# A change to a kernel

A Trainium2 kernel in Tile. Each change is traced through the code before it is run; then its result is given, and at the end why.

## The inputs

From the reference program:

~~~python
D_MODEL = 1024
BATCH = 1
SEQ = 256
DEPTH = 2
N_A = DEPTH // 2
N_B = DEPTH - N_A
CONV_W = 3
N_HEADS = 8
HEAD_DIM = D_MODEL // N_HEADS
BLOCK = 256
TOPK = 3
Q_CHUNK = 32
ROT_DIM = HEAD_DIM // 4
ROPE_THETA = 500000.0
MEM_LEN = 256
MEM_HEADS = 4
MEM_HEAD_DIM = D_MODEL // MEM_HEADS
D_FF = ((8 * D_MODEL + 3 * 256 - 1) // (3 * 256)) * 256
EPS = 1e-6
kernel_name = "yoco_shortconv_moba_hybrid"
_drawn_inputs = setup_inputs
def setup_inputs(seed: int = 0) -> dict:
    key = jax.random.key(seed)
    ks = jax.random.split(key, 24)
    f32 = jnp.float32
    def w(k, shape, fan_in):
        return jax.random.normal(k, shape, f32) * (fan_in ** -0.5)
    def gain(k, shape):
        return 1.0 + 0.02 * jax.random.normal(k, shape, f32)
    x = jax.random.normal(ks[0], (BATCH, SEQ, D_MODEL), f32)
    mem = jax.random.normal(ks[1], (BATCH, MEM_LEN, D_MODEL), f32)
    offset = jax.random.randint(ks[2], (BATCH, 1), 0, 8192, dtype=jnp.int32)
    positions = offset + jnp.arange(SEQ, dtype=jnp.int32)[None, :]
    return {
        "x": x,
        "mem": mem,
        "positions": positions,
        "norm_mix": gain(ks[3], (DEPTH, D_MODEL)),
        "norm_mem": gain(ks[4], (DEPTH, D_MODEL)),
        "norm_memkv": gain(ks[5], (DEPTH, D_MODEL)),
        "norm_ffn": gain(ks[6], (DEPTH, D_MODEL)),
        "norm_final": gain(ks[7], (D_MODEL,)),
        "conv_w_in": w(ks[8], (N_A, D_MODEL, 3 * D_MODEL), D_MODEL),
        "conv_w": w(ks[9], (N_A, CONV_W, D_MODEL), CONV_W),
        "conv_w_out": w(ks[10], (N_A, D_MODEL, D_MODEL), D_MODEL),
        "kv_norm": gain(ks[11], (D_MODEL,)),
        "w_kv": w(ks[12], (D_MODEL, 2 * D_MODEL), D_MODEL),
        "moba_w_q": w(ks[13], (N_B, D_MODEL, D_MODEL), D_MODEL),
        "moba_w_o": w(ks[14], (N_B, D_MODEL, D_MODEL), D_MODEL),
        "mem_w_q": w(ks[15], (DEPTH, D_MODEL, D_MODEL), D_MODEL),
        "mem_w_kv": w(ks[16], (DEPTH, D_MODEL, 2 * D_MODEL), D_MODEL),
        "mem_w_o": w(ks[17], (DEPTH, D_MODEL, D_MODEL), D_MODEL),
        "ffn_w_gu": w(ks[18], (DEPTH, D_MODEL, 2 * D_FF), D_MODEL),
        "ffn_w_down": w(ks[19], (DEPTH, D_FF, D_MODEL), D_FF),
    }
def setup_inputs(seed=0):
    import zlib
    import numpy as np
    out = dict(_drawn_inputs(seed))
    spreads = {}
    factors = {'norm_mem': 8.0, 'norm_memkv': 8.0, 'norm_ffn': 3.506, 'norm_final': 2.867, 'kv_norm': 8.0}
    for name, (base, spread) in spreads.items():
        noise = np.random.default_rng([zlib.crc32(name.encode()), seed]).standard_normal(out[name].shape)
        drawn = base * np.exp(spread * noise) if base else spread * noise
        out[name] = __import__('jax').numpy.asarray(drawn.astype(out[name].dtype))
    for name, factor in factors.items():
        out[name] = (out[name] * factor).astype(out[name].dtype)
    return out
~~~

## The kernel

This version passes the check below. Parts that the changes do not touch are left out, as marked.

~~~python
import math
from contextlib import ExitStack
import numpy as np
import concourse.bass as bass
import concourse.tile as tile
from concourse import mybir
from concourse._compat import with_exitstack
from concourse.masks import make_identity
F32 = mybir.dt.float32
F32R = mybir.dt.float32r
BF16 = mybir.dt.bfloat16
I32 = mybir.dt.int32
AF = mybir.ActivationFunctionType
OP = mybir.AluOpType
AX = mybir.AxisListType
P = 128
D = 1024
KD = D // P
T = 256
NH = 8
MH = 4
ROT = 32
HR = ROT // 2
DFF = 2816
NP = DFF // 256
EPS = 1e-6
MASKED = -1e30
LAG = 3
ROW_PAIRS = 2
RAWS = 5
WBUFS = 10
HALVES = 8
PAIRS = 4
SLACK = 100
COLD = 4700
HOLD = 300
AMPLE = 4
BANKWISE = 5
class Clock:
    COST = {"act": (50, 0.875), "dve": (67, 1.04), "pool": (460, 0.0)}
    def __init__(self):
        self.free = dict(pe=1300.0, act=0.0, dve=0.0, pool=0.0, dma=0.0)
        self.writes = {}
        self.last = 0.0
        self.table = None
    @property
    def now(self):
        return self.free["pe"]
    @staticmethod
    def span(ap):
        if ap.space == bass.MemoryType.PSUM:
            return ap.tensor.name, 0, 0
        return ap.tensor.name, ap.offset, ap.offset + sum(st * (n - 1) for st, n in ap.ap[1:])
    def ready(self, ap):
        name, a, b = self.span(ap)
        return max((t for c, d, t in self.writes.get(name, ()) if c <= b and a <= d), default=0.0)
    def note(self, engine, ns, outs, ins, latency=140):
        if engine == "pe" and self.now < COLD:
            ns *= 2
        start = max([self.free[engine]] + [self.ready(i) for i in ins])
        self.free[engine] = start + ns
        self.last = start + ns + latency
        for o in outs:
            name, a, b = self.span(o)
            kept = [w for w in self.writes.get(name, ()) if not (a <= w[0] and w[1] <= b)]
            self.writes[name] = kept + [(a, b, self.last)]
class Timed:
    def __init__(self, clock, name, engine):
        self.clock, self.name, self.engine = clock, name, engine
    def __getattr__(self, op):
        call = getattr(self.engine, op)
        def issue(out, *args, **kw):
            extra = [kw[k] for k in ("accum_out",) if kw.get(k) is not None]
            ins = [a for a in list(args) + list(kw.values()) if isinstance(a, bass.AP)]
            fixed, each = self.clock.COST[self.name]
            aps = sum(math.prod(a.shape[1:]) == 1 for a in ins)
            wide = max([math.prod(a.shape[1:]) for a in [out] + ins])
            for func in args:
                if func in (AF.Exp, AF.Silu, AF.Sin) and func != self.clock.table:
                    self.clock.table = func
                    fixed += 1280
            self.clock.note(self.name, fixed + each * wide + 80 * aps, [out] + extra,
                            [a for a in ins if not any(a is e for e in extra)])
            return call(out, *args, **kw)
        return issue
class Side:
    def __init__(self, clock, **free):
        self.clock = clock
        self.open = []
        self.free = free
        self.feed = None
    def start(self, gen):
        item = [0.0, gen, False, False, False]
        self.open.append(item)
        self.step(item, self.clock.last)
        return item
    def step(self, item, last=0.0):
# ... lines 98 to 100 left out
        try:
            self.clock.last = last
            pause = next(item[1])
            item[0] = self.clock.last if pause is None else self.clock.now + pause
            item[4] = pause == 0
        except StopIteration:
# ... lines 107 to 109 left out
    def poll(self):
        for item in sorted(self.open, key=lambda i: i[0]):
            if not item[2] and item[0] <= self.clock.now:
                self.step(item)
        soon = any(self.clock.now <= i[0] <= self.clock.now + HOLD for i in self.open)
        self.feed.pump(soon)
    def others(self, item=None):
        for other in list(self.open):
            if other is not item and not other[2]:
                self.step(other)
    def finish(self, item):
        while not item[2]:
            self.step(item)
            if not item[2] and item[4]:
                self.others(item)
    def hold(self, kind):
        while not self.free[kind]:
            yield 0
        self.free[kind] -= 1
    def grab(self, kind):
        while not self.free[kind]:
            self.others()
        self.free[kind] -= 1
    def give(self, kind):
        self.free[kind] += 1
class Feed:
    def __init__(self, clock, items, load, high, low):
        self.clock, self.items, self.load, self.high, self.low = clock, items, load, high, low
        self.loaded = self.highs = self.lows = self.taken = self.freed = 0
        self.raw, self.ready = {}, {}
        self.hooks = {}
        self.limit = 5
    def load_to(self, n):
        while self.loaded < min(n, self.limit, len(self.items)):
            for hook in self.hooks.pop(self.loaded, ()):
                hook()
            self.raw[self.loaded] = self.load(self.items[self.loaded])
            self.loaded += 1
    def next_high(self):
        n = self.highs
        assert n - self.freed < WBUFS
        self.clock.free["act"] = max(self.clock.free["act"], self.clock.now)
        self.load_to(n + 1)
        self.ready[n] = self.high(self.items[n], self.raw[n])
        self.highs += 1
    def next_low(self):
        n = self.lows
        self.low(self.items[n], self.raw.pop(n), *self.ready[n])
        self.lows += 1
        self.load_to(self.lows + RAWS)
    def pump(self, soon):
        if soon and self.lows - self.taken >= AMPLE:
            return
        now, free = self.clock.now, self.clock.free
        n = self.lows
        if n < self.highs and free["dve"] <= now + SLACK and self.clock.ready(self.ready[n][0]) <= now + SLACK:
            self.next_low()
        n = self.highs
        if n < self.loaded and n - self.freed < WBUFS and free["act"] <= now + SLACK:
            if self.clock.ready(self.raw[n]) <= now + SLACK:
                self.next_high()
    def split_next(self):
        self.next_high()
        self.next_low()
    def take(self, name):
        n = self.taken
        assert self.items[n]["name"] == name, (name, self.items[n]["name"])
        self.taken += 1
        while self.highs <= n:
            self.next_high()
        while self.lows <= n:
            self.next_low()
        return self.ready.pop(n)
    def free(self, n=1):
        self.freed += n
class Act:
    def __init__(self, side, units):
        self.side, self.units, self.jobs = side, units, {}
    def parts(self, k, c=slice(None)):
        return [self.units[k // 4][:, k % 4, r, c] for r in range(2)]
    def need(self, k, halves=(0, 1)):
        for h in halves:
            for key in ((h, k // 4), (h, ("head", k // 2))):
                for job in self.jobs.pop(key, ()):
                    self.side.finish(job)
    def add_job(self, h, g, job):
        self.jobs.setdefault((h, g), []).append(job)
@with_exitstack
def yoco_kernel(
    ctx: ExitStack,
    tc: tile.TileContext,
    x, mem, positions, norm_mix, norm_mem, norm_memkv, norm_ffn, norm_final,
    conv_w_in, conv_w, conv_w_out, kv_norm, w_kv, moba_w_q, moba_w_o,
    mem_w_q, mem_w_kv, mem_w_o, ffn_w_gu, ffn_w_down, out,
):
    nc = tc.nc
    inv_freq = [float(np.float32(500000.0 ** (-2.0 * i / ROT))) for i in range(HR)]
    const = ctx.enter_context(tc.tile_pool(name="const", bufs=1))
    raws = ctx.enter_context(tc.tile_pool(name="raws", bufs=RAWS))
    wts = ctx.enter_context(tc.tile_pool(name="wts", bufs=WBUFS))
    acts = ctx.enter_context(tc.tile_pool(name="acts", bufs=8))
    halves = ctx.enter_context(tc.tile_pool(name="halves", bufs=HALVES))
    gains = ctx.enter_context(tc.tile_pool(name="gains", bufs=1))
    small = ctx.enter_context(tc.tile_pool(name="small", bufs=4))
    pairs = ctx.enter_context(tc.tile_pool(name="pairs", bufs=PAIRS))
    feat = ctx.enter_context(tc.tile_pool(name="feat", bufs=2))
    ps_acc = ctx.enter_context(tc.tile_pool(name="ps_acc", bufs=4, space=bass.MemoryType.PSUM))
    ps_gu = ctx.enter_context(tc.tile_pool(name="ps_gu", bufs=2, space=bass.MemoryType.PSUM))
    ps_tp = ctx.enter_context(tc.tile_pool(name="ps_tp", bufs=2, space=bass.MemoryType.PSUM))
    ctx.enter_context(tc.manual_schedule())
    clock = Clock()
    vector, scalar, pool = (Timed(clock, n, e) for n, e in
                            (("dve", nc.vector), ("act", nc.scalar), ("pool", nc.gpsimd)))
    side = Side(clock, tp=2, gu=2, half=HALVES, pair=PAIRS)
    def acc_tile(name):
        return ps_acc.tile([P, 512], F32, tag="acc", name=name)
    def gu_tile(name):
        return ps_gu.tile([P, 2, T], F32, tag="gu", name=name)
    def tp_tile(name):
        return ps_tp.tile([P, 4, P], F32, tag="tp", name=name)
    def half_tile(name, shape=(P, 512)):
        side.grab("half")
        return held_half(name, shape)
    def held_half(name, shape=(P, 512)):
        return halves.tile(list(shape), F32, tag="half", name=name)
    def new_act(name):
        return Act(side, [acts.tile([P, 4, 2, T], F32R, tag="unit", name=f"{name}_{g}") for g in range(2)])
    def unit_f32(name, shape):
        return acts.tile(shape, F32, tag="unit", name=name)
    def tok(h):
        return slice(h * P, (h + 1) * P)
    def bank(b):
        return slice(b * 512, (b + 1) * 512)
    def mm(o, l, r, start, stop, ns):
        nc.tensor.matmul(o, l, r, start=start, stop=stop)
        clock.note("pe", ns, [o], [l, r], 200)
    def transpose(o, i):
        nc.tensor.transpose(o, i, ident[:i.shape[0], :i.shape[0]])
        clock.note("pe", 109, [o], [i], 200)
    def mm3(o, a, b, start, stop):
        ns = 0.4167 * math.prod(b[0].shape[1:]) + 2
        mm(o, a[0], b[1], start, False, ns)
        side.poll()
        mm(o, a[1], b[0], False, False, ns)
        side.poll()
        mm(o, a[0], b[0], False, stop, ns)
    def load(dst, src):
        nc.sync.dma_start(dst, src)
        clock.free["dma"] = max(clock.free["dma"], clock.now + 1100)
        clock.note("dma", 1.43 * math.prod(dst.shape[1:]), [dst], [], 900)
    def row_plan(name, w, c0, gain=None, pieces=1):
        return [dict(name=f"{name}_{k}", src=w[k * P:(k + 1) * P, c0:c0 + D], a=1, b=D,
                     gain=None if gain is None else (gain, k), pieces=pieces if k < 2 else 1) for k in range(KD)]
    def col_plan(name, w, c0):
        return [dict(name=f"{name}_{g}", src=w[g * 512:(g + 1) * 512, c0:c0 + T], a=4, b=T, gain=None, pieces=1)
                for g in range(2)]
    def load_chunk(it):
        raw = raws.tile([P, it["a"], it["b"]], F32, tag="raw", name=f"raw_{it['name']}")
        src = it["src"].rearrange("(a p) n -> p a n", p=P)
        n = it["b"] // it["pieces"]
        for i in range(it["pieces"]):
            load(raw[:, :, i * n:(i + 1) * n], src[:, :, i * n:(i + 1) * n])
        return raw
    def split(hi, lo, src):
        scalar.copy(hi, src)
        vector.tensor_sub(lo, src, hi)
    def chunk_pieces(it):
        n = it["b"] // it["pieces"]
        return [slice(i * n, (i + 1) * n) for i in range(it["pieces"])]
    def split_high(it, raw):
        hi = wts.tile([P, it["a"], it["b"]], F32R, tag="hi", name=f"hi_{it['name']}")
        lo = wts.tile([P, it["a"], it["b"]], F32R, tag="lo", name=f"lo_{it['name']}")
        for c in chunk_pieces(it):
            if it["gain"] is None:
                scalar.copy(hi[:, :, c], raw[:, :, c])
            else:
                scalar.activation(hi[:, :, c], raw[:, :, c], AF.Copy, scale=gain_col(*it["gain"]))
        return hi, lo
    def split_low(it, raw, hi, lo):
        for c in chunk_pieces(it):
            if it["gain"] is None:
                vector.tensor_sub(lo[:, :, c], raw[:, :, c], hi[:, :, c])
            else:
                vector.scalar_tensor_tensor(lo[:, :, c], raw[:, :, c], gain_col(*it["gain"]), hi[:, :, c],
                                            op0=OP.mult, op1=OP.subtract)
    def ffn_steps():
        steps, n = [], 0
        for jp in range(NP):
            steps.append(("gu", jp))
            while jp >= ROW_PAIRS and n < min(jp - 2, NP - LAG):
                steps.append(("down", n))
                n += 1
        return steps, list(range(n, NP))
    def ffn_plan(l):
        steps, last = ffn_steps()
        plan = []
        for kind, jp in steps + [("down", jp) for jp in last]:
            if kind == "gu":
                plan += col_plan(f"wg{l}_{jp}", ffn_w_gu[l], jp * T)
                plan += col_plan(f"wu{l}_{jp}", ffn_w_gu[l], DFF + jp * T)
            else:
                for k in (2 * jp, 2 * jp + 1):
                    plan.append(dict(name=f"wd{l}_{k}", src=ffn_w_down[l][k * P:(k + 1) * P, :], a=1, b=D,
                                     gain=None, pieces=1))
        return plan
    def q_plan(l):
        return [it for jp in range(4) for it in col_plan(f"mq{l}_{jp}", mem_w_q[l], jp * T)]
# ... lines 317 to 325 left out
    plan += q_plan(1) + row_plan("mo1", mem_w_o[1], 0) + ffn_plan(1)
    feed = side.feed = Feed(clock, plan, load_chunk, split_high, split_low)
    def mm_rows(acc, act, k, h, w, b, start, stop):
        act.need(k, (h,))
        mm3(acc, act.parts(k, tok(h)), [r[:, 0, bank(b)] for r in w], start, stop)
        side.poll()
    def mm_cols(acc, act, w, j):
        for k in range(KD):
            act.need(k)
            x_both = act.units[k // 4][:, k % 4].rearrange("p r t -> p (r t)")
            hi, lo = (r[:, k % 4, j * P:(j + 1) * P] for r in w[k // 4])
            mm(acc.rearrange("p r t -> p (r t)"), hi, x_both, k == 0, False, 0.4167 * 2 * T + 2)
            side.poll()
            mm(acc[:, 0, :], lo, act.parts(k)[0], False, k == KD - 1, 0.4167 * T + 2)
            side.poll()
    def col_sum(acc, t):
        scalar.copy(t, acc[:, 1, :])
        yield
        vector.tensor_add(t, t, acc[:, 0, :])
        yield
    STRAIGHT = [(0, k, b) for k in range(KD) for b in range(2)] + \
        [(1, k, b) for k in range(BANKWISE) for b in range(2)] + \
        [(1, k, b) for b in range(2) for k in range(BANKWISE, KD)]
    LATE = [(0, k, b) for k in range(6) for b in range(2)] + [(1, k, b) for k in range(2) for b in range(2)] + \
# ... lines 350 to 352 left out
    def proj_rows(act, name, done, order=STRAIGHT):
        chunks, accs = {}, {}
        for h, k, b in order:
            if (h, b) not in accs:
                accs[h, b] = acc_tile(f"acc_{name}_{h}_{b}")
            if k not in chunks:
                chunks[k] = feed.take(f"{name}_{k}")
            if h == 1 and b == 1:
                feed.free()
            mm_rows(accs[h, b], act, k, h, chunks[k], b, k == 0, k == KD - 1)
            if k == KD - 1:
                done(h, b, accs[h, b])
# ... lines 365 to 381 left out
    def split_steps(hi, lo, pt, kind="tp"):
        scalar.copy(hi, pt)
        yield
        vector.tensor_sub(lo, pt, hi)
        side.give(kind)
        yield
    def square_half(src, ss, b):
        junk = small.tile([P, 512], BF16, tag="junk", name="junk", bufs=2)
        scalar.activation(junk[:, :src.shape[1]], src, AF.Square, accum_out=ss[:, b:b + 1])
    def rstd_from(ss, rs):
        part = small.tile([P, 1], F32, tag="msp", name="msp")
        vector.tensor_scalar(part, ss[:, 0:1], 1.0 / D, EPS, op0=OP.mult, op1=OP.add)
        ms = small.tile([P, 1], F32, tag="ms", name="ms")
        vector.tensor_scalar(ms, ss[:, 1:2], 1.0 / D, part, op0=OP.mult, op1=OP.add)
        pool.tensor_tensor(rs, ms, neg_half, op=OP.pow)
    def load_gain(vec, name):
        g = gains.tile([P, D], F32, tag="gain", name=name)
        load(g, bass.AP(tensor=vec.tensor, offset=vec.offset, ap=[[0, P], [1, D]]))
        return g
    def keep(dst, acc, scale, b):
        if b == 0:
            scalar.activation(dst, acc, AF.Copy, scale=scale)
        else:
            vector.tensor_scalar(dst, acc, scale, None, op0=OP.mult)
    ident = const.tile([P, P], F32, name="ident")
    make_identity(nc, ident)
    neg_half = const.tile([P, 1], F32, name="neg_half")
    nc.gpsimd.memset(neg_half, -0.5)
    ones = const.tile([P, P], F32, name="ones")
    nc.gpsimd.memset(ones, 1.0)
    m_rs = const.tile([P, 2], F32, name="m_rs")
    m_rsb = const.tile([P, T], F32, name="m_rsb")
    g_cols = const.tile([P, 2, 7 * KD], F32, name="g_cols")
    GAINS = {"memkv0": (0, 0), "memkv1": (0, 1), "mem0": (1, 0), "mem1": (1, 1), "kv": (1, 2), "mix1": (1, 3)}
    def gain_col(name, k):
        t, i = GAINS[name]
        return g_cols[:, t, i * KD + k:i * KD + k + 1]
    def load_mem(h):
        ms = []
        for b in range(2):
            m = half_tile(f"m_{h}_{b}")
            load(m, mem[0, tok(h), bank(b)])
            ms.append(m)
        return ms
    def load_rows(n, vecs, name):
        r = half_tile(name)
        at = 0
        for v in vecs:
            v = v.rearrange("a (j p) -> (a j) p", p=P) if len(v.shape) == 2 else v.rearrange("(j p) -> j p", p=P)
            nc.sync.dma_start(r[at:at + v.shape[0], :P], v)
            at += v.shape[0]
        return r[:at, :P]
    m0, m1 = [None, None], [None, None]
    def load_start(b):
        for h, m in enumerate((m0, m1)):
            m[b] = half_tile(f"m_{h}_{b}")
            load(m[b], mem[0, tok(h), bank(b)])
    load_start(0)
    g_rows0 = load_rows(16, [norm_memkv], "g_rows0")
    mT0 = new_act("mT0")
    feed.load_to(2)
    load_start(1)
    feed.load_to(RAWS)
    warm = acc_tile("warm")
    def warm_up(n):
        for _ in range(n):
            transpose(warm[:, :P], ident)
    warm_up(10)
    def cols_from_rows(t, rows):
        pt = tp_tile("pt_g")
        transpose(pt[:, 0, :rows.shape[0]], rows)
        vector.tensor_copy(g_cols[:, t, :rows.shape[0]], pt[:, 0, :rows.shape[0]])
    def start_transpose(i):
        h, g = divmod(i, 2)
        pt = tp_tile("pt_m")
        for j in range(4):
            transpose(pt[:, j, :], (m0, m1)[h][g][:, j * P:(j + 1) * P])
        return pt
    def start_split(i, pt):
        h, g = divmod(i, 2)
        u = mT0.units[g]
        split(u[:, :, 0, tok(h)], u[:, :, 1, tok(h)], pt)
    pt0 = start_transpose(0)
    cols_ps = acc_tile("cols_ps")
    transpose(cols_ps[:, :16], g_rows0)
    side.give("half")
    vector.tensor_copy(g_cols[:, 0, :16], cols_ps[:, :16])
    start_split(0, pt0)
    start_split(2, start_transpose(2))
    feed.split_next()
    warm_up(6)
    def turn_rest():
        for i in (1, 3):
            while clock.ready(m0[1] if i == 1 else m1[1]) > clock.now:
                yield 100
            yield from turn_parts((m0, m1)[i // 2][1], mT0, i // 2, 1)
    rest_job = side.start(turn_rest())
    for h in range(2):
        mT0.add_job(h, 1, rest_job)
    def mem_rstd(ms, h):
        ss = small.tile([P, 2], F32, tag="ss", name="ss")
        for b in range(2):
            square_half(ms[b], ss, b)
        yield
        rstd_from(ss, m_rs[:, h:h + 1])
    def start_rstd():
        yield 9000
        yield from mem_rstd(m0, 0)
        yield
        yield from mem_rstd(m1, 1)
        side.finish(rest_job)
        for _ in range(4):
            side.give("half")
        yield 3000
        yield from side.hold("tp")
        pb = tp_tile("pb_rs")
        for h in range(2):
            diag = small.tile([P, P], F32, tag="diag", name="diag", bufs=1)
            vector.tensor_scalar(diag, ident, m_rs[:, h:h + 1], None, op0=OP.mult)
            yield
            mm(pb[:, h, :], ones, diag, True, True, 218)
            yield
        vector.tensor_copy(m_rsb, pb[:, :2, :].rearrange("p a b -> p (a b)"))
        side.give("tp")
    rstd_job = side.start(start_rstd())
    def mem_keys(name, mT, wait, ready=None):
        kT = Act(side, [])
        accs = [acc_tile(f"acc_{name}_{b}") for b in range(4)]
        def bank_done(b):
            yield wait[b]
            yield from side.hold("half")
            k_sb = held_half("k_sb", (P, 2, T))
            vector.tensor_mul(k_sb, accs[b].rearrange("p (a t) -> p a t", a=2),
                                 m_rsb[:, None, :].to_broadcast([P, 2, T]))
            yield
            u, j0 = kT.units[b // 2], 2 * (b % 2)
            scalar.copy(u[:, j0:j0 + 2, 0, :], k_sb)
            yield
            vector.tensor_sub(u[:, j0:j0 + 2, 1, :], k_sb, u[:, j0:j0 + 2, 0, :])
            side.give("half")
        def step(k, w, j, passes=((0, 0), (0, 1), (1, 0))):
            acc = accs[j // 2][:, (j % 2) * T:(j % 2 + 1) * T]
            mT.need(k)
            x = mT.parts(k)
            for a, b in passes:
                mm(acc, w[a][:, 0, j * P:(j + 1) * P], x[b], k == a == b == 0 and j % 2 == 0,
                   k == KD - 1 and a == 1 and j % 2 == 1, 0.4167 * T + 2)
                side.poll()
        for k in range(KD - 2):
            w = feed.take(f"{name}_{k}")
            if k == 0:
                for j0 in (0, 4):
                    for one in ((0, 0), (0, 1), (1, 0)):
                        for j in range(j0, j0 + 4):
                            step(k, w, j, (one,))
                feed.free()
                continue
            for j in range(KD):
                if j == KD - 1:
                    feed.free()
                step(k, w, j)
        ws = [feed.take(f"{name}_{k}") for k in (KD - 2, KD - 1)]
        for b in range(4):
            for i in range(2):
                for j in (2 * b, 2 * b + 1):
                    step(KD - 2 + i, ws[i], j)
            if ready is not None:
                side.finish(ready)
            if b % 2 == 0:
                kT.units.append(acts.tile([P, 4, 2, T], F32R, tag="unit", name=f"{name}_u{b // 2}"))
            kT.add_job(b % 2, b // 2, side.start(bank_done(b)))
        feed.free(2)
        return kT
    def mem_values(name, mT):
        vs = [acts.tile([P, 2, D], F32R, tag="unit", name=f"{name}_{h}") for h in range(2)]
        def keep_parts(h, b, acc):
            hi, lo = (vs[h][:, r, bank(b)] for r in range(2))
            scalar.activation(hi, acc, AF.Copy, scale=m_rs[:, h:h + 1])
            yield
            vector.scalar_tensor_tensor(lo, acc, m_rs[:, h:h + 1], hi, op0=OP.mult, op1=OP.subtract)
        jobs = []
        proj_rows(mT, name, lambda h, b, acc: jobs.append(side.start(keep_parts(h, b, acc))))
        return vs, jobs
    x_sb = const.tile([P, 2, D], F32, name="x_sb")
    stats, rstd = {}, {}
    def squares(h, b):
        if b == 0:
            stats[h] = small.tile([P, 2], F32, tag="ss", name="ss")
        square_half(x_sb[:, h, bank(b)], stats[h], b)
        if b == 1:
            yield
            rstd[h] = small.tile([P, 1], F32, tag="rs", name="rs")
            rstd_from(stats[h], rstd[h])
            yield
    class Plain:
        def __init__(self, name, gain=None):
            self.act = None
            self.name, self.gain = name, gain
        def fill(self, h, b):
            if self.act is None:
                self.act = new_act(self.name)
            def run():
                yield
                yield from turn_parts(x_sb[:, h, bank(b)], self.act, h, b, self.gain)
                yield from squares(h, b)
            self.act.add_job(h, b, side.start(run()))
    class Normed:
        def __init__(self, name, vec):
            self.act = None
            self.name, self.vec = name, vec
        def load_gain(self):
            self.gain = load_gain(self.vec, f"g_{self.name}")
        def fill(self, h, b):
            if self.act is None:
                self.act = new_act(self.name)
            if b == 0:
                self.first = side.start(self.square_first(h))
            else:
                job = side.start(self.run(h, self.first))
                for g in range(2):
                    self.act.add_job(h, g, job)
        def square_first(self, h):
            yield
            yield from squares(h, 0)
        def run(self, h, first):
            yield
            side.finish(first)
            yield from squares(h, 1)
            hns = []
            for g in range(2):
                yield from side.hold("half")
                hn = held_half("hn")
                vector.scalar_tensor_tensor(hn, x_sb[:, h, bank(g)], rstd[h], self.gain[:, bank(g)],
                                               op0=OP.mult, op1=OP.mult)
                hns.append(hn)
            yield
            for g in range(2):
                yield from turn_parts(hns[g], self.act, h, g)
                side.give("half")
    def residual(into):
        def done(h, b, acc):
            xs = x_sb[:, h, bank(b)]
            vector.tensor_add(xs, xs, acc)
            into.fill(h, b)
        return done
    in_mix = Normed("mix0", norm_mix[0])
    cs = const.tile([P, 2, 2, ROT], F32, name="cs")
    causal = const.tile([P, P], F32, name="causal")
    cw = const.tile([P, 3 * KD], F32, name="cw")
    def tables():
        nc.gpsimd.memset(causal, 0.0)
        nc.gpsimd.affine_select(out=causal, in_=causal, compare_op=OP.is_ge, fill=MASKED, base=0,
                                pattern=[[-1, P]], channel_multiplier=1)
        freq = const.tile([P, HR], F32, name="freq")
        for i in range(HR):
            nc.gpsimd.memset(freq[:, i:i + 1], inv_freq[i])
        g_rows1 = load_rows(32, [norm_mem, kv_norm, norm_mix[1]], "g_rows1")
        cw_rows = load_rows(3 * KD, [conv_w[0]], "cw_rows")
        pos_i = const.tile([P, 2], I32, name="pos_i")
        with nc.allow_non_contiguous_dma(reason="256 positions"):
            nc.sync.dma_start(pos_i, positions[0].rearrange("(h p) -> p h", p=P))
        yield 12000
        yield from side.hold("tp")
        pt = tp_tile("pt_c")
        transpose(pt[:, 0, :32], g_rows1)
        transpose(pt[:, 1, :3 * KD], cw_rows)
        side.give("half")
        side.give("half")
        yield
        vector.tensor_copy(g_cols[:, 1, :32], pt[:, 0, :32])
        vector.tensor_copy(cw, pt[:, 1, :3 * KD])
        side.give("tp")
        yield 25000
        pos_f = const.tile([P, 2], F32, name="pos_f")
        vector.tensor_copy(pos_f, pos_i)
        ang = const.tile([P, 2, HR], F32, name="ang")
        for h in range(2):
            vector.tensor_scalar(ang[:, h, :], freq, pos_f[:, h:h + 1], None, op0=OP.mult)
        turns = const.tile([P, 2, HR], F32, name="turns")
        magic = 1.5 * 2.0 ** 23
        vector.tensor_scalar(turns, ang, 1.0 / (2.0 * math.pi), magic, op0=OP.mult, op1=OP.add)
        yield
        vector.tensor_scalar(turns, turns, magic, None, op0=OP.subtract)
        rest = 2.0 * math.pi
        for bits in (5, 16, 24, 60):
            part = math.floor(rest * 2.0 ** bits) / 2.0 ** bits
            rest -= part
            vector.scalar_tensor_tensor(ang, turns, -part, ang, op0=OP.mult, op1=OP.add)
            yield
        lim = 3.1415925
        vector.tensor_scalar(ang, ang, lim, -lim, op0=OP.min, op1=OP.max)
        yield
        cosang = const.tile([P, 2, HR], F32, name="cosang")
        vector.scalar_tensor_tensor(cosang, ang, -1.0, ang, op0=OP.mult, op1=OP.max)
        vector.tensor_scalar(cosang, cosang, -1.0, math.pi / 2, op0=OP.mult, op1=OP.add)
        yield
        for i in range(2):
            scalar.activation(cs[:, :, 1, i * HR:(i + 1) * HR], ang, AF.Sin)
            scalar.activation(cs[:, :, 0, i * HR:(i + 1) * HR], cosang, AF.Sin)
        yield
    def start_x():
        in_mix.load_gain()
        for h in range(2):
            for b in range(2):
                load(x_sb[:, h, bank(b)], x[0, tok(h), bank(b)])
        def norm_x():
            while clock.ready(x_sb[:, 0, bank(0)]) > clock.now:
                yield 200
            for h in range(2):
                for b in range(2):
                    in_mix.fill(h, b)
                    yield 500
        x_job.append(side.start(norm_x()))
    x_job = []
    feed.hooks[5] = [start_x]
    feed.hooks[12] = [lambda: side.start(tables())]
    feed.limit = len(plan)
    feed.load_to(feed.lows + RAWS)
    memk0 = mem_keys("memk0", mT0, (1, 3000, 6000, 9000), rstd_job)
    def short_conv(act, into):
        yT = new_act("yT")
        def gate_sum(acc, c):
            yield from col_sum(acc, c)
            side.give("gu")
        def conv(j, acc, pieces, jobs):
            z, u = pieces
            yield from col_sum(acc, u)
            side.give("gu")
            side.finish(jobs[0])
            vector.tensor_mul(z, z, u)
            yield
            y = u
            scalar.activation(y, z, AF.Copy, scale=cw[:, 2 * KD + j:2 * KD + j + 1])
            yield
            for i in (1, 2):
                tap = cw[:, (2 - i) * KD + j:(2 - i) * KD + j + 1]
                vector.scalar_tensor_tensor(y[:, i:], z[:, :T - i], tap, y[:, i:], op0=OP.mult, op1=OP.add)
            yield
        def out_gate(j, acc, pieces, jobs):
            b = feat.tile([P, T], F32, tag="f2", name="b_sb")
            yield from col_sum(acc, b)
            side.finish(jobs[1])
            y = pieces[1]
            vector.tensor_mul(y, y, b)
            yield
            u = yT.units[j // 4]
            scalar.copy(u[:, j % 4, 0, :], y)
            yield
            vector.tensor_sub(u[:, j % 4, 1, :], y, u[:, j % 4, 0, :])
            yield
        for jp in range(4):
            wc, wu, wb = ([feed.take(f"{name}_{jp}_{g}") for g in range(2)] for name in ("wc", "wu", "wb"))
            for jj in range(2):
                j = 2 * jp + jj
                pieces = [feat.tile([P, T], F32, tag=f"f{i}", name=f"conv{i}") for i in range(2)]
                jobs = []
                for i, w in enumerate((wc, wu)):
                    side.grab("gu")
                    cu = gu_tile("cu")
                    mm_cols(cu, act, w, jj)
                    if jj:
                        feed.free(2)
                    jobs.append(side.start(gate_sum(cu, pieces[i]) if i == 0 else conv(j, cu, pieces, jobs)))
                pb = acc_tile("pb").rearrange("p (r t) -> p r t", r=2)
                mm_cols(pb, act, wb, jj)
                if jj:
                    feed.free(2)
                job = side.start(out_gate(j, pb, pieces, jobs))
                for h in range(2):
                    yT.add_job(h, j // 4, job)
        proj_rows(yT, "cout", residual(into))
    def softmax(s, p, scale, minus):
        mx = small.tile([P, 2], F32, tag="mx", name="mx")
        vector.tensor_reduce(mx, s, axis=AX.X, op=OP.max)
        nb = small.tile([P, 2], F32, tag="nb", name="nb")
        if isinstance(minus, float):
# ... lines 758 to 761 left out
        sums = small.tile([P, 2], F32, tag="sums", name="sums")
# ... lines 763 to 768 left out
        ri = small.tile([P, 2], F32, tag="ri", name="ri")
# ... lines 770 to 773 left out
    def mem_attention(l, kT, values, src, into):
# ... lines 775 to 777 left out
        sc = small.tile([P, 2, 2], F32, tag="sc", name="sc", bufs=1)
        def scales():
            for h in range(2):
                for i, f in enumerate((1.0 / 16.0, -1.0 / 16.0)):
                    vector.tensor_scalar(sc[:, i, h:h + 1], rstd[h], f, None, op0=OP.mult)
            yield
        def q_part(acc, q, dt):
            t = feat.tile([P, T], F32, tag=f"f{dt}", name="q_sb")
            yield from col_sum(acc, t)
            scalar.copy(q[:, dt, 0, :], t)
            yield
            vector.tensor_sub(q[:, dt, 1, :], t, q[:, dt, 0, :])
            yield
        def attend(n, q, q_jobs):
            yield
            for job in q_jobs:
                while not job[2]:
                    yield 0
            yield from side.hold("gu")
# ... lines 797 to 814 left out
            pT = pairs.tile([P, 2, 2, T], F32R, tag="pair", name="pT")
            yield
            yield from split_steps(pT[:, :, 0, :], pT[:, :, 1, :], pt.rearrange("p (m h) t -> p m (h t)", m=2))
            for job in v_jobs:
                side.finish(job)
            yield from side.hold("tp")
            po = tp_tile("po").rearrange("p (d h) t -> p d (h t)", d=2)
# ... lines 822 to 831 left out
        for jp in range(4):
            w = [feed.take(f"mq{l}_{jp}_{g}") for g in range(2)]
            side.grab("pair")
            q = pairs.tile([P, 2, 2, T], F32R, tag="pair", name="q")
            q_jobs = []
            for dt in range(2):
                acc = acc_tile("q_acc").rearrange("p (r t) -> p r t", r=2)
                mm_cols(acc, act, w, dt)
                if jp == dt == 0:
                    side.start(scales())
                q_jobs.append(side.start(q_part(acc, q, dt)))
            feed.free(2)
            job = side.start(attend(jp, q, q_jobs))
            for h in range(2):
                oT.add_job(h, ("head", jp), job)
        proj_rows(oT, f"mo{l}", residual(into), LATE)
    def swiglu(l, src, done, fine_end=False, at_end=None):
        act = src.act
        guT = Act(side, [])
        def unit_of(j):
            if j // 4 == len(guT.units):
                guT.units.append(acts.tile([P, 4, 2, T], F32R, tag="unit", name=f"guT{l}_{j // 4}"))
            return guT.units[j // 4], j % 4
        def gu_w(jp):
            return [[feed.take(f"{name}{l}_{jp}_{g}") for g in range(2)] for name in ("wg", "wu")]
        def silu(src):
            sg = feat.tile([P, T], F32, tag="f0", name="sg")
            scalar.activation(sg, src, AF.Silu)
            return sg
        def times(sg, up):
            gg = feat.tile([P, T], F32, tag="f1", name="gg")
            vector.tensor_mul(gg, up, sg)
            return gg
# ... lines 865 to 874 left out
            def turn():
                sg = silu(gu[:, 0, :])
                yield
                gg = times(sg, gu[:, 1, :])
                side.give("gu")
                yield
                yield from side.hold("tp")
                pt = tp_tile("pt_g")
                for i in range(2):
                    transpose(pt[:, i, :], gg[:, i * P:(i + 1) * P])
                yield
                yield from split_steps(u[:, j0:j0 + 2, 0, tok(h)], u[:, j0:j0 + 2, 1, tok(h)], pt[:, :2, :])
            guT.add_job(h, jp // 2, side.start(turn()))
        def gate_up(jp):
            w = gu_w(jp)
            for jj in range(2):
                u, j = unit_of(2 * jp + jj)
                pieces = [feat.tile([P, T], F32, tag=f"f{i}", name=f"gu_sb{i}") for i in range(2)]
                gate = None
                for part in range(2):
# ... lines 895 to 897 left out
                    if jj:
                        feed.free(2)
                    if part == 0:
                        gate = side.start(gate_steps(gu, pieces[0]))
# ... lines 902 to 905 left out
        def gate_steps(gu, g):
            yield from col_sum(gu, g)
            side.give("gu")
            scalar.activation(g, g, AF.Silu)
            yield
        def up_steps(gu, pieces, gate, hi, lo):
            yield from col_sum(gu, pieces[1])
            side.give("gu")
            side.finish(gate)
            g, up = pieces
            vector.tensor_mul(up, up, g)
            yield
            scalar.copy(hi, up)
            yield
            vector.tensor_sub(lo, up, hi)
            yield
        def down_w(jp):
            return [feed.take(f"wd{l}_{2 * jp + i}") for i in range(2)]
        def down(jp, w, h, b, acc=None, c=(0, 512), first=0, end=NP - 1):
            for i in range(2):
                k = 2 * jp + i
                guT.need(k, (h,))
                mm3(accs[h][b][:, c[0]:c[1]] if acc is None else acc, guT.parts(k, tok(h)),
                    [r[:, 0, b * 512 + c[0]:b * 512 + c[1]] for r in w[i]],
                    k == 2 * first, k == 2 * end + 1)
                side.poll()
        first = [gu_w(jp) for jp in range(ROW_PAIRS)]
        for h in range(2):
            for jp in range(ROW_PAIRS):
                gate_up_rows(jp, first[jp], h)
                if h == 1:
                    feed.free(4)
        accs = [[acc_tile(f"ff{l}_{h}_{b}") for b in range(2)] for h in range(2)]
        steps, last = ffn_steps()
        for kind, jp in steps[ROW_PAIRS:]:
            if kind == "gu":
                gate_up(jp)
            else:
                w = down_w(jp)
                for h in range(2):
                    for b in range(2):
                        if h == b == 1:
                            feed.free(2)
                        down(jp, w, h, b)
        if at_end is not None:
            at_end()
        ws = {jp: down_w(jp) for jp in last}
        for h in range(2):
            for b in range(2):
# ... lines 955 to 966 left out
                else:
                    for jp in last:
                        if h == b == 1:
                            feed.free(2)
                        down(jp, ws[jp], h, b)
                    done(h, b, accs[h][b])
    def moba(src, into):
# ... lines 974 to 979 left out
        def turned(dst, key):
            def turn(h, b, acc, r):
# ... lines 982 to 984 left out
                t = small.tile([P, 2, 4, ROT], F32, tag="rope", name="rope", bufs=1)
                for i in range(2):
                    vector.tensor_mul(t[:, i], v[:, :, :ROT], cs[:, h, i:i + 1, :].to_broadcast([P, 4, ROT]))
                vector.tensor_sub(v[:, :, :HR], t[:, 0, :, :HR], t[:, 1, :, HR:])
                vector.tensor_add(v[:, :, HR:ROT], t[:, 0, :, HR:], t[:, 1, :, :HR])
                yield
                yield from side.hold("tp")
# ... lines 992 to 1002 left out
            def done(h, b, acc):
                turning[key, h, b] = side.start(turn(h, b, acc, half_tile("r")))
            return done
        def attend(h, hp, oT):
            m = (h + 1) * P
            for hh in range(h + 1):
                for key in "qk":
                    side.finish(turning[key, hh, hp // 2])
            yield from side.hold("gu")
            s = gu_tile("s1")
# ... lines 1013 to 1032 left out
            yield
            while any((hh, hp // 2) not in v_jobs for hh in range(h + 1)):
                yield 200
            yield from side.hold("tp")
# ... lines 1037 to 1049 left out
        def mem_bank(g):
            mT1.units.append(acts.tile([P, 4, 2, T], F32R, tag="unit", name=f"mT1_{g}"))
            def turn_mem(h):
                yield 2000 * h
                yield from turn_parts(m_rows[h][g], mT1, h, g)
                side.give("half")
            for h in range(2):
                mT1.add_job(h, g, side.start(turn_mem(h)))
        mem_bank(0)
        oT = new_act("oT_moba")
        def attend_all():
            yield 1500
            for h in range(2):
                for hp in range(4):
                    attending[h, hp] = side.start(attend(h, hp, oT))
                    yield 4000
        every = side.start(attend_all())
        v_jobs = {}
        def keep_v(h, b, acc):
            keep(v_sb[:, h, bank(b)], acc, rstd[h], b)
            v_jobs[h, b] = True
        proj_rows(act, "v1", keep_v)
        mem_bank(1)
        memk1 = mem_keys("memk1", mT1, (1, 1, 3000, 6000))
        side.finish(every)
        for job in attending.values():
            side.finish(job)
        proj_rows(oT, "o1", residual(into))
        return memk1, mT1
    fin = {}
    def finish(h, b, acc, c=(0, 512)):
        g = fin["gain"]
        cols = slice(b * 512 + c[0], b * 512 + c[1])
        end = cols.stop == D
        xs = x_sb[:, h, cols]
        vector.tensor_add(xs, xs, acc)
        junk = small.tile([P, 512], BF16, tag="junk", name="junk", bufs=2)
        sq = small.tile([P, 1], F32, tag="sq", name="sq")
        scalar.activation(junk[:, :xs.shape[1]], xs, AF.Square, accum_out=sq)
        ms = small.tile([P, 1], F32, tag="ms", name="ms")
        vector.tensor_scalar(ms, sq, 1.0 / D, EPS if b == 0 else fin["ms"], op0=OP.mult, op1=OP.add)
        fin["ms"] = ms
        if b == 0:
            fin["y"] = half_tile("y0")
            vector.tensor_mul(fin["y"], xs, g[:, cols])
        if end:
            rs = small.tile([P, 1], F32, tag="rs", name="rs")
            pool.tensor_tensor(rs, ms, neg_half, op=OP.pow)
            y0 = fin["y"]
            scalar.activation(y0, y0, AF.Copy, scale=rs)
            nc.scalar.dma_start(out[0, tok(h), bank(0)], y0)
            y1 = half_tile("y1")
            vector.scalar_tensor_tensor(y1, x_sb[:, h, bank(1)], rs, g[:, bank(1)], op0=OP.mult, op1=OP.mult)
            nc.sync.dma_start(out[0, tok(h), bank(1)], y1)
    in_mem0, in_mem1, in_moba = Plain("mem0", "mem0"), Plain("mem1", "mem1"), Plain("moba")
    in_ffn0, in_ffn1 = Normed("ffn0", norm_ffn[0]), Normed("ffn1", norm_ffn[1])
    side.finish(x_job[0])
    short_conv(in_mix.act, in_mem0)
    memv0 = mem_values("memv0", mT0)
    mem_attention(0, memk0, memv0, in_mem0, in_ffn0)
    swiglu(0, in_ffn0, residual(in_moba))
    memk1, mT1 = moba(in_moba, in_mem1)
    memv1 = mem_values("memv1", mT1)
    mem_attention(1, memk1, memv1, in_mem1, in_ffn1)
    swiglu(1, in_ffn1, finish, fine_end=True, at_end=lambda: fin.update(gain=load_gain(norm_final, "g_final")))
_INS = ["x", "mem", "positions", "norm_mix", "norm_mem", "norm_memkv", "norm_ffn", "norm_final",
        "conv_w_in", "conv_w", "conv_w_out", "kv_norm", "w_kv", "moba_w_q", "moba_w_o",
        "mem_w_q", "mem_w_kv", "mem_w_o", "ffn_w_gu", "ffn_w_down"]
def kernel(**inputs):
    import concourse.bacc as bacc
    from concourse.bass_utils import run_bass_kernel_spmd
    nc = bacc.Bacc("TRN2", target_bir_lowering=False, num_devices=1, dynamic_dma_scratch_size=1024)
    arrays, args = {}, []
    for name in _INS:
        a = np.ascontiguousarray(inputs[name])
        arrays[f"in_{name}_dram"] = a
        args.append(nc.dram_tensor(f"in_{name}_dram", a.shape, mybir.dt.from_np(a.dtype), kind="ExternalInput").ap())
    args.append(nc.dram_tensor("out_dram", (1, T, D), F32, kind="ExternalOutput").ap())
    with tile.TileContext(nc) as tc:
        yoco_kernel(tc, *args)
    r = run_bass_kernel_spmd(nc, [arrays], core_ids=[0])
    return r.results[0]["out_dram"]
~~~

## The check

Each version is built for the chip and then run in the instruction-level simulator with its race detector on. The run must end, and the outputs must be finite and agree with the reference within bounds. A version can fail by a data race, a semaphore race, a deadlock, NaN or inf, wrong values, a read of memory that it has not written, or a refusal by the build. The simulator fills memory that was never written with NaN and refuses most reads of bytes that still belong to an earlier tile. Tile gives a tile its slot at its first write; tiles of one tag take their slots in the order in which the code first writes them, while other ready work may be reordered; a deadlock over slots is found when the kernel is built. The race detector takes semaphore waits and drains, with what follows from them, as order. Queue order serves between TensorE's matmuls and transposes, except in the row-tile case below; on another engine it does not order a compute instruction's write after an earlier compute instruction's read, whatever the distance. It also counts as data races, when nothing orders them, two engines on one PSUM bank and 32-partition quadrant, reads included; two matmuls from different row tiles of one tiling mode into one bank and quadrant; and two Pool instructions in which different Q7 cores both read or both write the same 16 partitions, the cores being counted from each operand's start partition. A wait on an engine's compute instruction covers its earlier compute instructions. Most reads of SBUF or PSUM bytes last written under another tensor's name are refused, padding included.

## Change 1, to the kernel above

~~~diff
--- before.py
+++ after.py
@@ -485,7 +485,7 @@
         yield
         rstd_from(ss, m_rs[:, h:h + 1])
     def start_rstd():
-        yield 9000
+        yield 14000
         yield from mem_rstd(m0, 0)
         yield
         yield from mem_rstd(m1, 1)
@@ -694,7 +694,7 @@
         x_job.append(side.start(norm_x()))
     x_job = []
     feed.hooks[5] = [start_x]
-    feed.hooks[12] = [lambda: side.start(tables())]
+    feed.hooks[15] = [lambda: side.start(tables())]
     feed.limit = len(plan)
     feed.load_to(feed.lows + RAWS)
     memk0 = mem_keys("memk0", mT0, (1, 3000, 6000, 9000), rstd_job)
~~~

### Trace

1. Hunks, in the diff's order.
 - `yield 9000` becomes `yield 14000` in `start_rstd`. This moves the emission of `square_half`/`rstd_from` on m0, m1, of the four `side.give("half")`, and of the `pb_rs` matmuls that fill `m_rsb`.
 - `feed.hooks[12]` becomes `feed.hooks[15]`. `tables()` starts three chunk loads later. It writes causal, freq, g_rows1, cw_rows, pos_i, and later `g_cols[:, 1]`, `cw` and `cs`. It takes two halves and one tp tile. No shape, tag or pool size changes.

2. Are the pauses real waits? `item[0] = self.clock.now + pause` only chooses when Python emits the code. Semaphores come from Tile, so the hunks change program order. The open dangers are a read emitted before its write, and credits that run out.

3. Hunk 1, readers. `bank_done` reads `m_rsb`. Before the first `bank_done` starts, `mem_keys` runs `if ready is not None: side.finish(ready)` with `rstd_job`. That steps the job to its end, including `tensor_copy(m_rsb, ...)`. `mem_values` reads `m_rs` later still. The write therefore comes first whatever the pause is.

4. Hunk 1, credits. Halves are 8: m takes 4, g_rows0 takes 1 and is given back, which leaves 4 free. `Normed.run` for mix0 takes 2 for each h, 4 in all, so both fit while the m tiles stay held longer. The job begins near 6.1 + 14 = 20 us on the PE clock. It calls `side.finish(rest_job)`, then gives 4. If `finish(ready)` meets it waiting for tp with pause 0, `others` steps the tp holders. m is last read by the squares and the rest transposes, both emitted before the gives. No slot cycle is seen.

5. Hunk 2, when does the hook fire? The plan's head is left out, but the takes give the order: memk0_0..7 are items 0..7, and wc, wu, wb of jp 0 are 8..13. Item 15 loads once `lows + 5 > 15`, so lows = 11, after the low split of item 10. That needs highs = 11, hence `10 - freed < 10`, freed of at least 1, which memk0_0 supplies early. At the latest, `short_conv` takes items 8..13 at once, which forces lows to 14 and the hook with it.

6. Readers of what `tables` writes. `g_cols[:, 1]` serves mem0, mem1, kv and mix1, first needed during the cout projection; `cs` is for moba. Both are far away. `cw` is the near one: `scalar.activation(y, z, AF.Copy, scale=cw[...])` in `conv` for j = 0. No job links `conv` to `tables`, so only the modelled clock orders them.

7. Is `cw` written before that read? Take S as the start of `short_conv` and H as the hook time. wc and wu cost 8 × 537 ns each, so `conv` starts near S + 8.6 us. Its copy, add and multiply steps take about 1.6 us or more, so the read is near S + 10.2 or later. The write follows `yield 12000`, a tp tile, two transposes and a yield, near H + 12.5. The write is first if H is earlier than S by about 2.3 us, less when ACT and DVE queues delay the conv steps.

8. Estimating H. DMA reaches 12.6 us after item 4, then gain and x to 17.0, then 1.464 us per chunk: item 10 is ready near 26.7. Its high split takes about 1 us, so H is about 27.7 if ACT and DVE are free. Before the change item 7 governed, near 24.

9. Estimating S. memk0 costs 2.6 us per k. k = 0 ends near 10.5, and seven more give 28.7. Side transposes add 8 + 16 at 109 ns, about 2.6 us, and the two `pb` matmuls 0.4. S is about 31.8. The write is then near 40.2 and the read near 42.

10. Can contention spoil it? Squares of mem and x and the norm splits share ACT in 18–28 us, and hunk 1 moves the mem squares there. This may push H by 1 to 2 us, but delayed splits of items 6 and 7 push S as well. `turn_parts` is left out, so its cost is only estimated. The margin is about a microsecond either way.

11. Halves at the later hook: `tables` grabs 2 when the m tiles have been given back, near 22 us, and `bank_done` holds few. `grab` would step others anyway. `pos_i` and `freq` are written under their own names before use.

12. Weighing. No race, semaphore or space fault follows; Tile regenerates the waits. The riskiest access is `conv`'s `cw` read for j = 0. It is covered only by the estimate that `vector.tensor_copy(cw, ...)` near 40 us is emitted before it near 42. Should that estimate fail, the read would meet unwritten memory. The forecast is a narrow pass.

Verdict before the run: it passes the check (chance of passing: 60 in 100).

### Result

The version read memory that it had not written, or went out of bounds.

~~~text
RuntimeError: Attempt to read data for sbuf tensor cw_172 (id: 29) accessed memory that's uninitialized
~~~

## Trying a fix

Step 6 found it: `cw_172` is its unlinked `cw`, read by `conv` before `tables`, now at `feed.hooks[15]`, emits the copy. The repair needs a job link; `cs` lacks one too. Splitting `tables` lets `short_conv` finish the `cw` part without forcing the angles.

~~~diff
--- before.py
+++ after.py
@@ -652,4 +652,6 @@
         vector.tensor_copy(cw, pt[:, 1, :3 * KD])
         side.give("tp")
+        table_jobs.append(side.start(angles(pos_i, freq)))
+    def angles(pos_i, freq):
         yield 25000
         pos_f = const.tile([P, 2], F32, name="pos_f")
@@ -694,6 +696,7 @@
         x_job.append(side.start(norm_x()))
     x_job = []
+    table_jobs = []
     feed.hooks[5] = [start_x]
-    feed.hooks[15] = [lambda: side.start(tables())]
+    feed.hooks[15] = [lambda: table_jobs.append(side.start(tables()))]
     feed.limit = len(plan)
     feed.load_to(feed.lows + RAWS)
@@ -742,4 +745,6 @@
                     if jj:
                         feed.free(2)
+                    if i == 1:
+                        side.finish(table_jobs[0])
                     jobs.append(side.start(gate_sum(cu, pieces[i]) if i == 0 else conv(j, cu, pieces, jobs)))
                 pb = acc_tile("pb").rearrange("p (r t) -> p r t", r=2)
@@ -972,4 +977,5 @@
                     done(h, b, accs[h][b])
     def moba(src, into):
+        side.finish(table_jobs[1])
         act = src.act
         kT = unit_f32("kT", [P, NH, T])
~~~

Taking items 8 to 13 fires the hook before the first `conv` starts, so `table_jobs[0]` exists, and `side.finish` emits both table copies before any `cw` read. `table_jobs[1]` is appended when that job ends, long before `moba`. Pools are unchanged. The new risk is a forced `side.hold("tp")`, but that is the pattern already used for `rstd_job`, with `others` stepping the holders. A later fault hidden by the first remains possible, so a pass is likely, not certain. Chance of passing: 88 in 100.

The patched version passed the check.

The pass bears out the missing order: the finish in `short_conv` emits the `cw` copy before `conv` starts, whatever the clock; no chip ran it. This cures the fault and keeps both delays of the change. At the first finish the rest of the 12000 pause may be skipped. The `cs` link in `moba`, whose opening lines are left out of the printed kernel, was not tested alone.

## Why change 1 failed

The rule is in the check: a version can fail by a read of memory that it has not written. Tile can only order a read after a write that the code has already emitted, and a modelled pause promises no such order. Before the change a timing margin alone protected these lines: by the trace's estimates, hook near 24 us and write near 36.5. A chip would be harmed too (not run): the code gives the taps no value before this read.

The trace in hindsight. Step 7 went wrong, and step 12 rested on it. It says "wc and wu cost 8 × 537 ns each". `mm_cols` charges `0.4167 * 2 * T + 2` and `0.4167 * T + 2` for each k, about 215 and 109 ns, so 324 ns rather than 537. Two calls take 5.2 us, not 8.6.

The figure was never set against those two lines. With it corrected, step 9's read "near 42" falls near 38.6, before the write near 40.2, so the trace's own H and S already point to the failure. Step 7's condition becomes a hook about 5.7 us before S, not 2.3.

Step 8 also leaves out `if soon and self.lows - self.taken >= AMPLE: return`, which can only hold the splits back and make the hook later.

Step 6 found the right place and rightly said that no job links `conv` to `tables`; the patched version supplies that link. Step 10 then called the margin about a microsecond either way; with the figure corrected the write comes about 1.6 us after the read, and even the margin as written was no ground for leaning to a pass.

To carry over. When a change delays a job whose write reaches its reader only through modelled pauses, look on the reader's path for a `finish`, or for a loop that waits for the job or for a flag that it sets. If there is none, recompute both emission times from the cost expressions in the code before trusting a margin of a few microseconds.
